# A change to a kernel

A Trainium2 kernel in Tile for eight cores. Each change is traced through the code before it is run; then its result is given, and at the end why.

## The inputs

From the reference program:

~~~python
D_MODEL = 4096
BATCH = 1
SEQ = 256
DEPTH = 1
CHUNK = 64
WINDOW = 128
WIN_CHUNKS = WINDOW // CHUNK
ATTN_HEAD_DIM = 128
ATTN_Q_HEADS = D_MODEL // 256
ATTN_KV_HEADS = ATTN_Q_HEADS // 4
ATTN_WIDTH = ATTN_Q_HEADS * ATTN_HEAD_DIM
KV_WIDTH = ATTN_KV_HEADS * ATTN_HEAD_DIM
HGRN_HEADS = D_MODEL // 256
HGRN_EXPAND = 128
HGRN_HEAD_V = 128
HGRN_WIDTH = HGRN_HEADS * HGRN_EXPAND
HGRN_V_WIDTH = HGRN_HEADS * HGRN_HEAD_V
SPLITS = (ATTN_WIDTH, KV_WIDTH, KV_WIDTH, ATTN_WIDTH,
          HGRN_WIDTH, HGRN_WIDTH, HGRN_V_WIDTH, HGRN_V_WIDTH,
          D_MODEL, D_MODEL)
N_IN = int(sum(SPLITS))
SPLIT_POINTS = tuple(int(p) for p in np.cumsum(SPLITS)[:-1])
EPS = 1e-6
kernel_name = "hybrid_swa_sink_hgrn2_gated_merge"
_drawn_inputs = setup_float32
def setup_float32(seed: int = 0) -> dict:
    key = jax.random.key(0)
    ks = jax.random.split(key, 10)
    f32 = jnp.float32
    x = jax.random.normal(ks[0], (BATCH, SEQ, D_MODEL), f32)
    norm_gain = 1.0 + 0.02 * jax.random.normal(ks[1], (DEPTH, D_MODEL), f32)
    w_in = jax.random.normal(ks[2], (DEPTH, D_MODEL, N_IN), f32) * D_MODEL ** -0.5
    attn_sinks = 0.5 * jax.random.normal(ks[3], (DEPTH, ATTN_Q_HEADS), f32)
    lb_logits = jax.random.normal(ks[4], (DEPTH + 1, HGRN_WIDTH), f32)
    hgrn_norm_gain = 1.0 + 0.02 * jax.random.normal(ks[5], (DEPTH, HGRN_V_WIDTH), f32)
    w_up_attn = jax.random.normal(ks[6], (DEPTH, ATTN_WIDTH, D_MODEL), f32) * ATTN_WIDTH ** -0.5
    w_up_hgrn = jax.random.normal(ks[7], (DEPTH, HGRN_V_WIDTH, D_MODEL), f32) * HGRN_V_WIDTH ** -0.5
    w_out = jax.random.normal(ks[8], (DEPTH, D_MODEL, D_MODEL), f32) * D_MODEL ** -0.5
    final_norm_gain = 1.0 + 0.02 * jax.random.normal(ks[9], (D_MODEL,), f32)
    return {"x": x, "norm_gain": norm_gain, "w_in": w_in, "attn_sinks": attn_sinks,
            "lb_logits": lb_logits, "hgrn_norm_gain": hgrn_norm_gain,
            "w_up_attn": w_up_attn, "w_up_hgrn": w_up_hgrn, "w_out": w_out,
            "final_norm_gain": final_norm_gain}
def setup_float32(seed=0):
    import zlib
    import numpy as np
    out = dict(_drawn_inputs(seed))
    spreads = {}
    factors = {'norm_gain': 5.871, 'attn_sinks': 8.0, 'hgrn_norm_gain': 8.0, 'final_norm_gain': 2.81}
    for name, (base, spread) in spreads.items():
        noise = np.random.default_rng([zlib.crc32(name.encode()), seed]).standard_normal(out[name].shape)
        drawn = base * np.exp(spread * noise) if base else spread * noise
        out[name] = __import__('jax').numpy.asarray(drawn.astype(out[name].dtype))
    for name, factor in factors.items():
        out[name] = (out[name] * factor).astype(out[name].dtype)
    return out
def setup_inputs():
    return {k: jnp.asarray(v).astype(jnp.bfloat16) for k, v in setup_float32(0).items()}
~~~

## The kernel

This version passes the check below.

~~~python
import numpy as np
import concourse.bass as bass
from concourse import mybir
from concourse.masks import make_identity
from concourse.libnrt import PhysicalAddress, get_dma_mask_from_physical, logical_to_physical_core_id
BF = mybir.dt.bfloat16
F32 = mybir.dt.float32
U8 = mybir.dt.uint8
ALU = mybir.AluOpType
ACT = mybir.ActivationFunctionType
AX = mybir.AxisListType
C8 = ("core_a", "core_b", "hbm")
EPS = 1e-6
SCALE = 128 ** -0.5
LEVELS = [64, 32, 16, 8, 4, 2, 1]
def input_shard_spec():
    return {
        "x": (None, None, C8),
        "norm_gain": (None, C8),
        "w_out": (None, None, C8),
        "final_norm_gain": (C8,),
        "attn_sinks": (None, C8),
        "lb_logits": (None, C8),
        "hgrn_norm_gain": (None, C8),
        "w_up_attn": (None, None, C8),
        "w_up_hgrn": (None, None, C8),
    }
def _level_masks():
    s = np.arange(128)[:, None]
    t = np.arange(128)[None, :]
    m = np.zeros((128, len(LEVELS) + 2, 64), np.uint8)
    for i, h in enumerate(LEVELS):
        right = (np.arange(128) // h) % 2 == 1
        m[:, i] = ((s // (2 * h) == t // (2 * h)) & ((s // h) % 2 == 0))[:, right]
    m[:, len(LEVELS):] = np.eye(128, dtype=np.uint8).reshape(128, 2, 64)
    return m
def kernel(tc, ins, outs):
    nc = tc.nc
    ET = mybir.EngineType
    SP, VE, SE, TE, PL = ET.SP, ET.DVE, ET.Activation, ET.PE, ET.Pool
    V, S, P, PE, SY = nc.vector, nc.scalar, nc.gpsimd, nc.tensor, nc.sync
    x = ins["x"][0]
    w_in = ins["w_in"][0]
    out = outs[0][0]
    pidv = V.partition_id()
    masks_d = nc.inline_tensor(_level_masks(), name="masks_d")
    G8 = [list(range(8))]
    with (
        tc.sbuf_pool(name="cst", bufs=1) as c,
        tc.sbuf_pool(name="strm", bufs=6) as strm,
        tc.sbuf_pool(name="tmp", bufs=2) as tmp,
        tc.psum_pool(name="pj", bufs=3) as pj,
        tc.psum_pool(name="sm", bufs=3) as smp,
        tc.psum_pool(name="po", bufs=2) as po,
    ):
        ev_kv = c.tile([128, 8, 256], BF, name="ev_kv")
        ev_a = c.tile([128, 8, 512], BF, tag="ev_a", name="ev_a")
        ev_b = c.tile([128, 8, 512], BF, tag="ev_b", name="ev_b")
        ev_y = [c.tile([128, 8, 256], BF, name=f"ev_y{j}") for j in range(4)]
        ev_o = [c.tile([128, 8, n + 2], BF, name=f"ev_o{t}") for t, n in enumerate((512, 262, 262))]
        ev_xa = c.tile([128, 2, 8, 256], BF, tag="ev_xa", name="ev_xa")
        ev_xb = c.tile([128, 8 * 514], BF, tag="ev_xb", name="ev_xb")
        ev_x = [ev_xa[:, 0], ev_xa[:, 1], ev_xb[:, 0:2048].rearrange("p (r n) -> p r n", r=8), ev_xb[:, 2048:4112].rearrange("p (r n) -> p r n", r=8)]
        shared = [ev_xa[:], ev_xb[:]] + [ev_kv[:], ev_a[:], ev_b[:]] + [e[:] for e in ev_y] + [e[:] for e in ev_o]
        ones_b = c.tile([128, 128], BF, name="ones_b")
        V.memset(ones_b[:], 1.0)
        prm = c.tile([4, 128], BF, name="prm")
        prm2 = c.tile([6, 128], BF, name="prm2")
        identb = c.tile([128, 128], BF, name="identb")
        xr = c.tile([128, 2, 512], BF, name="xr")
        xv = x.rearrange("(t p) d -> p t d", p=128)
        make_identity(nc, identb[:])
        wf = [strm.tile([128, 16, 256], BF, tag="w", name=f"wf{i}") for i in range(2)]
        wq = [strm.tile([128, 16, 256], BF, tag="w", name=f"wqb{i}") for i in range(2)]
        w_in_j = w_in.rearrange("(r j p) n -> j p r n", j=4, p=128)
        def hload(eng, pid, w, col, j, rs=((0, 4), (4, 8))):
            for r, re in rs:
                k = 8 * (j % 2)
                eng.dma_start(out=w[j // 2][:, k + r:k + re, :], in_=w_in_j[j][:, r:re, bass.ds(pid * 256 + col, 256)])
        def xt(k):
            return ev_x[k % 4][:, k // 4, 0:256]
        xres = c.tile([128, 2, 256], BF, name="xres")
        def wload_in(col, ncols, k0, nk, name, parts=1):
            t = strm.tile([128, nk, ncols], BF, tag="w", name=name)
            n = nk // parts
            for i in range(parts):
                k1 = k0 + n * i
                SY.dma_start(out=t[:, n * i:n * i + n, :], in_=w_in[128 * k1:128 * (k1 + n), bass.ds(col, ncols)].rearrange("(k p) n -> p k n", p=128))
            return t
        ones_f = c.tile([128, 128], F32, name="ones_f")
        P.memset(ones_f[:], 1.0)
        epsc = c.tile([128, 2], F32, name="epsc")
        P.memset(epsc[:, 0:1], EPS)
        P.memset(epsc[:, 1:2], 128 * EPS)
        warm = c.tile([128, 2], F32, name="warm")
        S.activation(warm[:], epsc[:], ACT.Sqrt)
        AT = c.tile([128, 4, 128], BF, name="AT")
        P.memset(AT[:], 0.0)
        vmix = c.tile([128, 2, 128], BF, name="vmix")
        P.memset(vmix[:], 0.0)
        masks = c.tile([128, len(LEVELS) + 2, 64], U8, name="masks")
        sinkb = c.tile([128, 2], BF, name="sinkb")
        gainT = c.tile([128, 4], F32, name="gainT")
        mine = [c.tile([128, 258 if j == 3 else 256], BF, name=f"mine{j}") for j in range(4)]
        fps = [po.tile([128, 256], F32, tag="o", name=f"fps{h}") for h in range(2)]
        qps = [pj.tile([128, 256], F32, tag="p", name=f"qps{h}") for h in range(2)]
        def load_gain():
            prm_ps = smp.tile([128, 4], BF, tag="s", name="prm_ps")
            PE.transpose(prm_ps[:], prm[:], identb[0:4, 0:4])
            V.tensor_copy(gainT[:], prm_ps[:])
        prmT = c.tile([128, 6], F32, name="prmT")
        def load_prm2():
            prm2_ps = smp.tile([128, 6], BF, tag="s", name="prm2_ps")
            PE.transpose(prm2_ps[:], prm2[:], identb[0:6, 0:6])
            V.tensor_copy(prmT[:], prm2_ps[:])
        RB = c.tile([128, 256], F32, name="RB")
        RBh = c.tile([128, 256], F32, name="RBh")
        def make_rb():
            rb_ps = smp.tile([128, 256], F32, tag="s", name="rb_ps")
            for i in range(2):
                PE.matmul(rb_ps[:], ones_b[:], dg[:, i, :, :].rearrange("p t n -> p (t n)"), start=i == 0, stop=i == 1)
            V.tensor_scalar(RBh[:], rb_ps[:], 0.5, None, ALU.mult)
            V.tensor_copy(RB[:], rb_ps[:])
        def proj_w(w0, w1, col, hooks={}):
            ps = pj.tile([128, 256], F32, tag="p", name="pj_ps")
            for k in range(32):
                if k in hooks:
                    hooks[k]()
                wt, kk = (w0, k) if w1 is None else ((w0, k) if k < 16 else (w1, k - 16))
                PE.matmul(ps[:], wt[:, kk, col:col + 128], xt(k), start=k == 0, stop=k == 31)
            return ps
        def wpair(col, name, parts=1):
            return [wload_in(col, 256, 0, 16, name + "0", parts), wload_in(col, 256, 16, 16, name + "1", parts)]
        with tc.collective(replica_groups=G8, shared_outs=shared, sems=16) as cc:
            def bcast(dst, src, i):
                n = cc.remote_dma_broadcast_einops(dst, src, remote_sem=cc.sems[i], repeat="R p f -> S p R f")
                cc.wait_inc(cc.sems[i], n, acquire=[dst])
            fg = tmp.tile([128, 2, 256], F32, tag="f2", name="fg", bufs=4)
            kb = c.tile([128, 2, 256], BF, name="kb")
            def f_evac():
                make_rb()
                ft = tmp.tile([128, 2, 256], F32, tag="f2", name="ft", bufs=4)
                for h in range(2):
                    V.tensor_tensor(ft[:, h, :], fps[h][:], RBh[:], ALU.mult)
                    S.activation(ft[:, h, :], ft[:, h, :], ACT.Tanh)
                    V.tensor_scalar(fg[:, h, :], ft[:, h, :], lc1[:, h:h + 1], lc2[:, h:h + 1], ALU.mult, ALU.add)
                    V.tensor_scalar(kb[:, h, :], fg[:, h, :], -1.0, 1.0, ALU.mult, ALU.add)
            def silu_evac(ps, z, r, h):
                V.tensor_tensor(z[:, h, :], ps[:], RBh[:], ALU.mult)
                th = tmp.tile([128, 256], F32, tag="th", name="th")
                S.activation(th[:], z[:, h, :], ACT.Tanh)
                V.scalar_tensor_tensor(r[:, h, :], th[:], 1.0, z[:, h, :], ALU.add, ALU.mult)
            def silu(col, name, dt, parts=1, hooks=({}, {})):
                w = wpair(col, "w" + name, parts)
                r = c.tile([128, 2, 256], dt, name="r" + name)
                z = tmp.tile([128, 2, 256], F32, tag="f2", name="z" + name, bufs=4)
                for h in range(2):
                    silu_evac(proj_w(w[0], w[1], 128 * h, hooks[h]), z, r, h)
                return r
            def x_piece(j):
                V.tensor_scalar(mine[j][:, 0:256], x_ps[j > 0][:, j, :], gainT[:, j:j + 1], None, ALU.mult)
                bcast(ev_x[j], mine[j][:], 12 + j)
            def head_mm(w, pss, j):
                for r4 in (0, 4):
                    for h in range(2):
                        for r in range(r4, r4 + 4):
                            PE.matmul(pss[h][:], w[j // 2][:, 8 * (j % 2) + r, 128 * h:128 * h + 128], ev_x[j][:, r, 0:256], start=j == 0 and r == 0, stop=j == 3 and r == 7)
            warm_ps = pj.tile([128, 128], F32, tag="p", name="warm_ps")
            def warm_up(n):
                for i in range(n):
                    PE.matmul(warm_ps[:], ones_b[:], ones_b[:], start=True, stop=True)
            with tc.manual_schedule(engines={TE, VE, SE, SP}):
                SY.dma_start(out=xr[:], in_=xv[:, :, :])
                SY.dma_start(out=prm[:], in_=ins["norm_gain"][0].rearrange("(k p) -> k p", p=128))
                SY.dma_start(out=masks[:], in_=masks_d[:, :, :])
                SY.dma_start(out=sinkb[:], in_=ins["attn_sinks"][:, :].to_broadcast([128, 2]))
                pida = S.partition_id()
                hload(S, pida, wf, 7168, 0)
                hload(S, pida, wq, 5120, 0, ((0, 2),))
                pid = SY.partition_id()
                S.dma_start(out=prm2[0:4, :], in_=ins["lb_logits"][:, :].rearrange("l (h p) -> (l h) p", p=128))
                S.dma_start(out=prm2[4:6, :], in_=ins["hgrn_norm_gain"][0].rearrange("(h p) -> h p", p=128))
                warm_up(22)
                load_gain()
                x_ps = [smp.tile([128, 4, 256], BF, tag="s", name=f"x_ps{i}") for i in range(2)]
                for j in range(4):
                    for t in range(2):
                        PE.transpose(x_ps[j > 0][:, j, 128 * t:128 * t + 128], xr[:, t, 128 * j:128 * j + 128], identb[:])
                x_piece(0)
                with nc.allow_low_precision(reason="the sum is kept in fp32 and rounded once when it is written"):
                    for t in range(2):
                        jk = tmp.tile([128, 512], BF, tag="jk", name="jk", bufs=1)
                        S.activation(jk[:], xr[:, t, :], ACT.Square, accum_out=mine[3][:, 256 + t:257 + t])
                V.tensor_copy(wq[0][:, 2, 0:1], mine[0][:, 0:1])
                hload(SY, pid, wq, 5120, 0, ((2, 4), (4, 8)))
                V.tensor_copy(wf[0][:, 8, 0:1], mine[0][:, 0:1])
                hload(SY, pid, wf, 7168, 1, ((0, 4),))
                warm_up(24)
                for j in range(4):
                    if j < 3:
                        V.tensor_copy(wf[(j + 1) // 2][:, 8 * ((j + 1) % 2) + 4, 0:1], ev_x[j][:, 0, 0:1])
                        x_piece(j + 1)
                        hload(SY, pid, wf, 7168, j + 1, ((4, 8),))
                        hload(SY, pid, wq, 5120, j + 1)
                        if j < 2:
                            hload(SY, pid, wf, 7168, j + 2, ((0, 4),))
                    if j == 2:
                        load_prm2()
                    head_mm(wf, fps, j)
                    if j < 3:
                        head_mm(wq, qps, j)
                ss = c.tile([128, 2], F32, name="ss")
                V.tensor_reduce(ss[:], ev_x[3][:, :, 256:258].rearrange("p r t -> p t r"), AX.X, ALU.add)
                rs = c.tile([128, 2], F32, name="rs")
                S.activation(rs[:], ss[:], ACT.Sqrt, bias=epsc[:, 0:1], scale=1.0 / 4096)
                V.reciprocal(rs[:], rs[:])
                dg = c.tile([128, 2, 2, 128], BF, name="dg")
                for t in range(2):
                    V.tensor_scalar(dg[:, 0, t, :], identb[:], rs[:, t:t + 1], None, ALU.mult)
                    V.scalar_tensor_tensor(dg[:, 1, t, :], identb[:], rs[:, t:t + 1], dg[:, 0, t, :], ALU.mult, ALU.subtract)
                hg = c.tile([128, 2], F32, name="hg")
                V.tensor_scalar(hg[:], prmT[:, 4:6], 128.0 ** 0.5, None, ALU.mult)
                lb = c.tile([128, 2], F32, name="lb")
                V.tensor_tensor(lb[:], prmT[:, 2:4], prmT[:, 0:2], ALU.subtract)
                S.activation(lb[:], lb[:], ACT.Exp)
                V.tensor_scalar(lb[:], lb[:], 1.0, None, ALU.add)
                V.reciprocal(lb[:], lb[:])
                V.tensor_scalar(lb[:], lb[:], 2.0 ** -63, None, ALU.max)
                lc1 = c.tile([128, 2], F32, name="lc1")
                V.tensor_scalar(lc1[:], lb[:], -0.5, 0.5, ALU.mult, ALU.add)
                lc2 = c.tile([128, 2], F32, name="lc2")
                V.tensor_tensor(lc2[:], lb[:], lc1[:], ALU.add)
            with tc.manual_schedule(engines={TE, SP}):
                f_evac()
                head_mm(wq, qps, 3)
                qb = c.tile([128, 2, 256], BF, name="rqb")
                zq = tmp.tile([128, 2, 256], F32, tag="f2", name="zqb", bufs=4)
                for h in range(2):
                    silu_evac(qps[h], zq, qb, h)
                gl = tmp.tile([128, 2, 256], F32, tag="f2", name="gl", bufs=4)
                S.activation(gl[:], fg[:], ACT.Ln)
                Gc = c.tile([128, 2, 256], F32, name="Gc")
                for h in range(2):
                    V.tensor_tensor_scan(Gc[:, h, :], ones_f[:, 0:1].to_broadcast([128, 256]), gl[:, h, :], 0.0, ALU.mult, ALU.add)
                w = wpair(pid * 256 + 9216, "wi", 4)
                Vh = c.tile([128, 2, 256], BF, name="Vh")
                pss = [pj.tile([128, 256], F32, tag="p", name="pj_ps") for t in range(2)]
                for k4 in range(8):
                    for t in range(2):
                        for k in range(4 * k4, 4 * k4 + 4):
                            PE.matmul(pss[t][:], xt(k)[:, 128 * t:128 * t + 128], w[k // 16][:, k % 16, :], start=k == 0, stop=k == 31)
                for t in range(2):
                    V.tensor_scalar(Vh[:, t, :], pss[t][:], rs[:, t:t + 1], None, ALU.mult)
                Gf = Gc[:].rearrange("p h t -> p (h t)")
                kf_ = kb[:].rearrange("p h t -> p (h t)")
                qf_ = qb[:].rearrange("p h t -> p (h t)")
                AXc = c.tile([128, 2, 128], BF, name="AXc")
                osq = c.tile([128, 2, 256], BF, name="osq")
                oun = c.tile([128, 2, 256], F32, name="oun")
                def level(li):
                    h = ([128] + LEVELS + [0])[li]
                    if h:
                        nb = 512 // (2 * h)
                        Gv = Gf.rearrange("p (b u) -> p b u", u=2 * h)
                        D = tmp.tile([128, nb, 2 * h], F32, tag="D", name="D")
                        V.tensor_tensor(D[:], Gv, Gv[:, :, h - 1:h].to_broadcast([128, nb, 2 * h]), ALU.subtract)
                        E = tmp.tile([128, nb, 2 * h], BF, tag="E", name="E")
                        S.activation(E[:, :, h:], D[:, :, h:], ACT.Exp)
                        S.activation(E[:, :, :h], D[:, :, :h], ACT.Exp, scale=-1.0)
                        T = tmp.tile([128, nb, 2 * h], BF, tag="T", name="T", bufs=3)
                        V.tensor_tensor(T[:, :, h:], E[:, :, h:], qf_.rearrange("p (b u) -> p b u", u=2 * h)[:, :, h:], ALU.mult)
                        V.tensor_tensor(T[:, :, :h], E[:, :, :h], kf_.rearrange("p (b u) -> p b u", u=2 * h)[:, :, :h], ALU.mult)
                        L = R = T[:].rearrange("p b u -> p (b u)")
                    else:
                        L, R = kf_, qf_
                    if h == 128:
                        aps = smp.tile([128, 2, 128], F32, tag="s", name="ax_ps")
                        for hd in range(2):
                            PE.matmul(aps[:, hd, :], L[:, 256 * hd:256 * hd + 128], R[:, 256 * hd + 128:256 * hd + 256], start=True, stop=True)
                        V.tensor_copy(AXc[:], aps[:])
                    elif h:
                        nbi = 64 // h
                        aps = smp.tile([128, 4, nbi, h], F32, tag="s", name="al_ps")
                        for i in range(4):
                            PE.matmul(aps[:, i], L[:, 128 * i:128 * i + 128], T[:, nbi * i:nbi * i + nbi, h:], start=True, stop=True)
                        mk = masks[:, li - 1, :].rearrange("p (b u) -> p b u", u=h).unsqueeze(1).to_broadcast([128, 4, nbi, h])
                        V.copy_predicated(AT[:].rearrange("p i (b u) -> p i b u", u=2 * h)[:, :, :, h:], mk, aps[:])
                    else:
                        aps = smp.tile([128, 4, 128], F32, tag="s", name="al_ps")
                        for i in range(4):
                            PE.matmul(aps[:, i, :], L[:, 128 * i:128 * i + 128], R[:, 128 * i:128 * i + 128], start=True, stop=True)
                        mk = masks[:, len(LEVELS):, :].rearrange("p a b -> p (a b)").unsqueeze(1).to_broadcast([128, 4, 128])
                        V.copy_predicated(AT[:], mk, aps[:])
                def h_out():
                    o_ps = smp.tile([128, 2, 256], F32, tag="s", name="o_ps")
                    for hd in range(2):
                        hs = slice(128 * hd, 128 * hd + 128)
                        PE.matmul(o_ps[:, hd, 0:128], Vh[:, 0, hs], AT[:, 2 * hd, :], start=True, stop=True)
                        PE.matmul(o_ps[:, hd, 128:256], Vh[:, 1, hs], AT[:, 2 * hd + 1, :], start=True, stop=False)
                        PE.matmul(o_ps[:, hd, 128:256], Vh[:, 0, hs], AXc[:, hd, :], start=False, stop=True)
                    S.activation(osq[:], o_ps[:], ACT.Square)
                    V.tensor_copy(oun[:], o_ps[:])
                def h_norm():
                    n_ps = smp.tile([128, 512], F32, tag="s", name="n_ps")
                    PE.matmul(n_ps[:], ones_b[:], osq[:].rearrange("p h t -> p (h t)"), start=True, stop=True)
                    rn = tmp.tile([128, 2, 256], F32, tag="f2", name="rn", bufs=4)
                    S.activation(rn[:].rearrange("p h t -> p (h t)"), n_ps[:], ACT.Ln, bias=epsc[:, 1:2])
                    S.activation(rn[:], rn[:], ACT.Exp, scale=-0.5)
                    V.tensor_tensor(oun[:], oun[:], rn[:], ALU.mult)
                w = wpair(pid * 256, "wq", 2)
                qa = c.tile([128, 2, 256], BF, name="qa")
                for h in range(2):
                    ps = proj_w(w[0], w[1], 128 * h, {k: (lambda l=3 * h + n: level(l)) for n, k in enumerate((4, 14, 24))})
                    V.tensor_tensor(qa[:, h, :], ps[:], RB[:], ALU.mult)
                wkv = wload_in(pid % 2 * 512 + pid // 2 * 128 + 2048, 128, 0, 32, "wkv", 2)
                kvm = c.tile([128, 256], BF, name="kvm")
                ps = proj_w(wkv, None, 0, {2: lambda: level(6), 12: lambda: level(7), 22: lambda: level(8)})
                V.tensor_tensor(kvm[:], ps[:], RB[:], ALU.mult)
                bcast(ev_kv[:], kvm[:], 0)
                vt = c.tile([128, 2, 128], BF, name="vt")
                prb = c.tile([128, 4, 128], BF, name="prb")
                pT = c.tile([128, 4, 128], BF, name="pT")
                oa = c.tile([128, 2, 256], F32, name="oa")
                def att1():
                    kv = c.tile([128, 2, 256], BF, name="kv")
                    V.tensor_copy(kv[:], ev_kv[:, bass.ds(pidv // 2 * 2, 2), :])
                    v_ps = smp.tile([128, 2, 128], BF, tag="s", name="v_ps")
                    for t in range(2):
                        PE.transpose(v_ps[:, t, :], kv[:, 1, 128 * t:128 * t + 128], identb[:])
                    V.tensor_copy(vt[:], v_ps[:])
                    V.tensor_copy(vmix[0:64, :, :], v_ps[0:64, :, :])
                    V.tensor_copy(vmix[64:128, 1, :], v_ps[64:128, 0, :])
                    s_ps = smp.tile([128, 4, 128], F32, tag="s", name="s_ps")
                    for hd in range(2):
                        for t in range(2):
                            PE.matmul(s_ps[:, 2 * hd + t, :], qa[:, hd, 128 * t:128 * t + 128], kv[:, 0, 128 * t:128 * t + 128], start=True, stop=True)
                    for hd in range(2):
                        PE.matmul(s_ps[0:64, 2 * hd + 1, 64:128], qa[:, hd, 128:192], kv[:, 0, 64:128], start=True, stop=True)
                    for hd in range(2):
                        V.memset(s_ps[0:64, 2 * hd, 64:128], -1e30)
                    mx = c.tile([128, 4], F32, name="mx")
                    V.tensor_reduce(mx[:], s_ps[:], AX.X, ALU.max)
                    sk = sinkb[:].unsqueeze(2).to_broadcast([128, 2, 2])
                    nm = c.tile([128, 4], F32, name="nm")
                    V.scalar_tensor_tensor(nm[:].rearrange("p (h t) -> p h t", h=2), mx[:].rearrange("p (h t) -> p h t", h=2), SCALE, sk, ALU.mult, ALU.max)
                    V.tensor_scalar(nm[:], nm[:], -1.0, None, ALU.mult)
                    pr = tmp.tile([128, 4, 128], F32, tag="f2", name="pr", bufs=4)
                    den = c.tile([128, 4], F32, name="den")
                    for i in range(4):
                        S.activation(pr[:, i, :], s_ps[:, i, :], ACT.Exp, bias=nm[:, i:i + 1], scale=SCALE, accum_out=den[:, i:i + 1])
                    es = c.tile([128, 4], F32, name="es")
                    V.tensor_tensor(es[:].rearrange("p (h t) -> p h t", h=2), sk, nm[:].rearrange("p (h t) -> p h t", h=2), ALU.add)
                    S.activation(es[:], es[:], ACT.Exp)
                    V.tensor_tensor(den[:], den[:], es[:], ALU.add)
                    V.reciprocal(den[:], den[:])
                    V.tensor_tensor(prb[:], pr[:], den[:].unsqueeze(2).to_broadcast([128, 4, 128]), ALU.mult)
                def att2():
                    pT_ps = smp.tile([128, 4, 128], BF, tag="s", name="pT_ps")
                    for i in range(4):
                        PE.transpose(pT_ps[:, i, :], prb[:, i, :], identb[:])
                    V.tensor_copy(pT[:], pT_ps[:])
                def att3():
                    oa_ps = smp.tile([128, 2, 256], F32, tag="s", name="oa_ps")
                    for hd in range(2):
                        for t in range(2):
                            PE.matmul(oa_ps[:, hd, 128 * t:128 * t + 64], vmix[:, t, :], pT[:, 2 * hd + t, 0:64], start=True, stop=True)
                            PE.matmul(oa_ps[:, hd, 128 * t + 64:128 * t + 128], vt[:, t, :], pT[:, 2 * hd + t, 64:128], start=True, stop=True)
                    V.tensor_copy(oa[:], oa_ps[:])
                za = silu(pid * 256 + 3072, "za", F32, 1, ({2: h_out, 22: h_norm}, {}))
                zb = silu(pid * 256 + 11264, "zb", F32, 1, ({24: att1}, {}))
                aT = c.tile([128, 512], BF, name="aT")
                def attn_done():
                    att3()
                    V.tensor_tensor(aT[:].rearrange("p (h t) -> p h t", h=2), oa[:], za[:], ALU.mult)
                    bcast(ev_a[:], aT[:], 1)
                bT = c.tile([128, 512], BF, name="bT")
                for hd in range(2):
                    V.scalar_tensor_tensor(bT[:, 256 * hd:256 * hd + 256], zb[:, hd, :], hg[:, hd:hd + 1], oun[:, hd, :], ALU.mult, ALU.mult)
                bcast(ev_b[:], bT[:], 2)
                tg = [c.tile([128, 4, 256], F32, name=f"tg{i}") for i in range(2)]
                for i, base in enumerate((13312, 17408)):
                    for q in range(2):
                        w = wpair(pid * 512 + (base + 256 * q), f"wg{i}{q}")
                        for h in range(2):
                            ps = proj_w(w[0], w[1], 128 * h, ({16: att2}, {4: attn_done})[h] if i + q == 0 else {})
                            V.tensor_tensor(tg[i][:, 2 * q + h, :], ps[:], RBh[:], ALU.mult)
                            S.activation(tg[i][:, 2 * q + h, :], tg[i][:, 2 * q + h, :], ACT.Tanh)
            if True:
                fgain = c.tile([128, 2, 256], BF, name="fgain")
                V.tensor_copy(fgain[:, 0, 0:1], tg[0][:, 1, 0:1])
                V.tensor_copy(xres[:, 0, 0:1], tg[0][:, 1, 0:1])
                SY.dma_start(out=fgain[:], in_=ins["final_norm_gain"][:].rearrange("(o h n) -> o h n", o=1, h=2).to_broadcast([128, 2, 256]))
                SY.dma_start(out=xres[:], in_=xv[:, 0, :].rearrange("p (h n) -> p h n", h=2))
                xr2 = c.tile([128, 2, 256], BF, name="xr2")
                V.tensor_copy(xr2[:, 0, 0:1], tg[0][:, 1, 0:1])
                fgh = c.tile([128, 256], BF, name="fgh")
                for h in range(2):
                    SY.dma_start(out=xr2[64 * h:64 * h + 64, :, :], in_=x[128:256, 256 * h:256 * h + 256].rearrange("(i t) n -> t i n", i=2))
                    V.tensor_scalar(fgh[64 * h:64 * h + 64, :], fgain[64 * h:64 * h + 64, h, :], 0.5, None, ALU.mult)
                V.tensor_scalar(xr2[:], xr2[:], 2.0, None, ALU.mult)
                pair = c.tile([128, 128], BF, name="pair")
                for h in range(2):
                    V.tensor_tensor(pair[:, 64 * h:64 * h + 64], identb[:, 0:64], identb[:, 64:128], ALU.add)
                wup = []
                wua = c.tile([128, 2, 8, 512], BF, tag="xr", name="wua")
                for q in range(2):
                    V.tensor_copy(wua[:, q, 0, 0:1], bT[:, 0:1])
                for i, nme in enumerate(("w_up_attn", "w_up_hgrn")):
                    for q in range(2):
                        t = wua[:, q] if i == 0 else strm.tile([128, 8, 512], BF, tag="w", name=f"wup{i}{q}")
                        SY.dma_start(out=t if i == 0 else t[:], in_=ins[nme][0][1024 * q:1024 * q + 1024, :].rearrange("(k p) n -> p k n", p=128))
                        wup.append(t)
                wo = []
                wov = ins["w_out"][0].rearrange("(r j p) n -> j p r n", j=4, p=128)
                for j in range(4):
                    t = c.tile([128, 8, 512], BF, tag="ev_x" + "ab"[j - 2], name=f"wo{j}") if j >= 2 else strm.tile([128, 8, 512], BF, tag="w", name=f"wo{j}")
                    SY.dma_start(out=t[:], in_=wov[j])
                    wo.append(t)
            for j in range(4):
                pab = []
                for i, ev in enumerate((ev_a, ev_b)):
                    ps = pj.tile([128, 256], F32, tag="p", name="up_ps")
                    for k in range(16):
                        PE.matmul(ps[:], wup[2 * i + k // 8][:, k % 8, 128 * j:128 * j + 128], ev[:, k // 2, 256 * (k % 2):256 * (k % 2) + 256], start=k == 0, stop=k == 15)
                    pab.append(ps)
                t1 = tmp.tile([128, 256], F32, tag="t1", name="t1")
                V.scalar_tensor_tensor(t1[:], tg[0][:, j, :], 1.0, pab[0][:], ALU.add, ALU.mult)
                t2 = tmp.tile([128, 256], F32, tag="t2", name="t2")
                V.scalar_tensor_tensor(t2[:], tg[1][:, j, :], 1.0, pab[1][:], ALU.add, ALU.mult)
                ym = c.tile([128, 256], BF, name=f"ym{j}")
                V.tensor_tensor(ym[:], t1[:], t2[:], ALU.add)
                bcast(ev_y[j][:], ym[:], 3 + j)
            S.activation(warm[:], tg[1][:, 3, 0:2], ACT.Sqrt, bias=epsc[:, 0:1], scale=0.0)
            def to_rank0(*sends):
                for arm in tc.SwitchCoreId([PL]):
                    me = arm.logical % 8
                    first = arm.logical - me
                    phys = [logical_to_physical_core_id(first + r, arm.node_id_4) for r in range(8)]
                    routes = [get_dma_mask_from_physical(p, phys[0]) for p in phys]
                    root = PhysicalAddress.from_phys(phys[0], node_id=arm.node_id_4)
                    for dst, i, c0, c1 in sends:
                        if me:
                            P.memset(dst[:, 1:, c0:c1], 0.0)
                    for dst, i, c0, c1 in sends:
                        if me:
                            cc.remote_dma(dst[:, me, c0:c1], dst[:, 0, c0:c1], remote_sem=cc.sems[i], pid=root.pnc, routing_id=root.rid, dma_engine_mask=routes[me])
                        else:
                            cc.wait_inc(cc.sems[i], sum(bin(m).count("1") for m in routes[1:]), acquire=[dst[:, 1:, c0:c1]])
            for t in (1, 2):
                P.memset(ev_o[t][:, 0, 0:4], 0.0)
                P.memset(ev_o[t][:, 0, 260:264], 0.0)
            st = c.tile([128, 3], F32, name="st")
            ops = {}
            def out_part(i, c0, cn, js):
                if i not in ops:
                    ops[i] = po.tile([128, cn], F32, tag="o", name=f"out_ps{i}")
                for j in js:
                    for r in range(8):
                        PE.matmul(ops[i][:], ev_y[j][:, r, 0:128], wo[j][:, r, c0:c0 + cn], start=j == 0 and r == 0, stop=j == 3 and r == 7)
            def out_full(i):
                c0 = 256 * i
                xn = c.tile([128, 256], F32, name=f"xn{i}")
                V.scalar_tensor_tensor(xn[:], ops[i][:], 0.5, xres[:, i, :], ALU.mult, ALU.add)
                jk = tmp.tile([128, 256], BF, tag="jk", name="jk3", bufs=1)
                with nc.allow_low_precision(reason="the sum is kept in fp32 and rounded once when it is written"):
                    S.activation(jk[:], xn[:], ACT.Square, accum_out=ev_o[0][:, 0, 512 + i:513 + i])
                V.tensor_tensor(ev_o[0][:, 0, c0:c0 + 256], xn[:], fgain[:, i, :], ALU.mult)
                to_rank0((ev_o[0], 7 + i, c0, c0 + 256 + 2 * i))
            def out_half(i, t, c0, cn):
                ps = po.tile([128, cn], F32, tag="o", name=f"out_ps{i}")
                fused = i == 4
                if fused:
                    for h in range(2):
                        PE.matmul(ps[64 * h:64 * h + 64, :], identb[:, 64 * h:64 * h + 64], xr2[:, t - 1, c0:c0 + cn], start=True, stop=False)
                for j in range(4):
                    for r in range(8):
                        for h in range(2):
                            PE.matmul(ps[64 * h:64 * h + 64, :], ev_y[j][:, r, 64 + 64 * t:128 + 64 * t], wo[j][:, r, 256 * h + c0:256 * h + c0 + cn], start=not fused and j == 0 and r == 0, stop=j == 3 and r == 7)
                src = ps
                if not fused:
                    src = c.tile([128, cn], F32, name=f"xn{i}")
                    V.tensor_tensor(src[:], ps[:], xr2[:, t - 1, c0:c0 + cn], ALU.add)
                q = 260 if c0 else 3
                jk = tmp.tile([128, cn], BF, tag="jk", name="jk3", bufs=1)
                with nc.allow_low_precision(reason="the sum is kept in fp32 and rounded once when it is written"):
                    S.activation(jk[:], src[:], ACT.Square, scale=0.5, accum_out=ev_o[t][:, 0, q:q + 1])
                V.tensor_tensor(ev_o[t][:, 0, 4 + c0:4 + c0 + cn], src[:], fgh[:, c0:c0 + cn], ALU.mult)
                return ev_o[t], 7 + i, 4 + c0 if c0 else 0, 264 if c0 else 4 + cn
            def rstd(t, src):
                S.activation(st[:, t:t + 1], src, ACT.Sqrt, bias=epsc[:, 0:1], scale=1.0 / 4096)
                V.reciprocal(st[:, t:t + 1], st[:, t:t + 1])
            def finish0():
                V.tensor_reduce(st[:, 0:1], ev_o[0][:, :, 512:514], AX.XY, ALU.add)
                rstd(0, st[:, 0:1])
                ob = c.tile([128, 2, 8, 256], BF, tag="ev_a", name="ob0")
                for h in range(2):
                    V.tensor_scalar(ob[:, h, :, :], ev_o[0][:, :, 256 * h:256 * h + 256], st[:, 0:1], None, ALU.mult)
                    (S if h else SY).dma_start(out=out[0:128, :].rearrange("p (r h n) -> h p r n", r=8, h=2)[h], in_=ob[:, h, :, :])
            tots = {}
            def total(t, q, start, stop):
                if start:
                    tots[t] = smp.tile([128, 1], F32, tag="s", name=f"tot{t}")
                for r in range(8):
                    PE.matmul(tots[t][:], pair[:], ev_o[t][:, r, q:q + 1], start=start and r == 0, stop=stop and r == 7)
            def finish(t):
                rstd(t, tots[t][:])
                ob = c.tile([128, 8, 256], BF, tag=f"tg{t - 1}", name=f"ob{t}")
                dst = out[64 + 64 * t:128 + 64 * t, :].rearrange("t (r h n) -> h t r n", r=8, h=2)
                for h in range(2):
                    V.tensor_scalar(ob[64 * h:64 * h + 64], ev_o[t][64 * h:64 * h + 64, :, 4:260], st[64 * h:64 * h + 64, t:t + 1], None, ALU.mult)
                    (S if h and t == 2 else SY).dma_start(out=dst[h], in_=ob[64 * h:64 * h + 64])
            with tc.manual_schedule(engines={TE, VE, SE, SP}):
                out_part(0, 0, 256, (0, 1, 2))
                out_part(1, 256, 256, (0,))
                out_part(0, 0, 256, (3,))
                out_full(0)
                out_part(1, 256, 256, (1, 2, 3))
                out_full(1)
                finish0()
                to_rank0(out_half(2, 1, 0, 256))
                to_rank0(out_half(3, 2, 0, 192), out_half(4, 2, 192, 64))
                total(1, 3, True, True)
                finish(1)
                total(2, 3, True, False)
                total(2, 260, False, True)
                finish(2)
~~~

## The check

Each version is built for the chip and then run in the instruction-level simulator with its race detector on. The run must end, and the outputs must be finite and agree with the reference within bounds. A version can fail by a data race, a semaphore race, a deadlock, NaN or inf, wrong values, a read of memory that it has not written, or a refusal by the build. The simulator fills memory that was never written with NaN and refuses most reads of bytes that still belong to an earlier tile. Tile gives a tile its slot at its first write; tiles of one tag take their slots in the order in which the code first writes them, while other ready work may be reordered; a deadlock over slots is found when the kernel is built. The race detector takes semaphore waits and drains, with what follows from them, as order. Queue order serves between TensorE's matmuls and transposes, except in the row-tile case below; on another engine it does not order a compute instruction's write after an earlier compute instruction's read, whatever the distance. It also counts as data races, when nothing orders them, two engines on one PSUM bank and 32-partition quadrant, reads included; two matmuls from different row tiles of one tiling mode into one bank and quadrant; and two Pool instructions in which different Q7 cores both read or both write the same 16 partitions, the cores being counted from each operand's start partition. A wait on an engine's compute instruction covers its earlier compute instructions. Most reads of SBUF or PSUM bytes last written under another tensor's name are refused, padding included.

## Change 1, to the kernel above

~~~diff
--- before.py
+++ after.py
@@ -17,8 +17,6 @@
     return {
         "x": (None, None, C8),
         "norm_gain": (None, C8),
-        "w_out": (None, None, C8),
-        "final_norm_gain": (C8,),
         "attn_sinks": (None, C8),
         "lb_logits": (None, C8),
         "hgrn_norm_gain": (None, C8),
@@ -61,7 +59,8 @@
         ev_xa = c.tile([128, 2, 8, 256], BF, tag="ev_xa", name="ev_xa")
         ev_xb = c.tile([128, 8 * 514], BF, tag="ev_xb", name="ev_xb")
         ev_x = [ev_xa[:, 0], ev_xa[:, 1], ev_xb[:, 0:2048].rearrange("p (r n) -> p r n", r=8), ev_xb[:, 2048:4112].rearrange("p (r n) -> p r n", r=8)]
-        shared = [ev_xa[:], ev_xb[:]] + [ev_kv[:], ev_a[:], ev_b[:]] + [e[:] for e in ev_y] + [e[:] for e in ev_o]
+        xa = c.tile([128, 2, 8, 512], BF, tag="xrw", name="xa")
+        shared = [ev_xa[:], ev_xb[:], xa[:, 1]] + [ev_kv[:], ev_a[:], ev_b[:]] + [e[:] for e in ev_y] + [e[:] for e in ev_o]
         ones_b = c.tile([128, 128], BF, name="ones_b")
         V.memset(ones_b[:], 1.0)
         prm = c.tile([4, 128], BF, name="prm")
@@ -131,7 +130,7 @@
             return ps
         def wpair(col, name, parts=1):
             return [wload_in(col, 256, 0, 16, name + "0", parts), wload_in(col, 256, 16, 16, name + "1", parts)]
-        with tc.collective(replica_groups=G8, shared_outs=shared, sems=16) as cc:
+        with tc.collective(replica_groups=G8, shared_outs=shared, sems=17) as cc:
             def bcast(dst, src, i):
                 n = cc.remote_dma_broadcast_einops(dst, src, remote_sem=cc.sems[i], repeat="R p f -> S p R f")
                 cc.wait_inc(cc.sems[i], n, acquire=[dst])
@@ -191,6 +190,8 @@
                     for t in range(2):
                         jk = tmp.tile([128, 512], BF, tag="jk", name="jk", bufs=1)
                         S.activation(jk[:], xr[:, t, :], ACT.Square, accum_out=mine[3][:, 256 + t:257 + t])
+                for d in range(4):
+                    S.activation(xa[:, 0, 2 * d:2 * d + 2, :].rearrange("p q (t n) -> p q t n", t=2), xr[:].rearrange("p t (q n) -> p q t n", q=2), ACT.Copy)
                 V.tensor_copy(wq[0][:, 2, 0:1], mine[0][:, 0:1])
                 hload(SY, pid, wq, 5120, 0, ((2, 4), (4, 8)))
                 V.tensor_copy(wf[0][:, 8, 0:1], mine[0][:, 0:1])
@@ -317,6 +318,7 @@
                 ps = proj_w(wkv, None, 0, {2: lambda: level(6), 12: lambda: level(7), 22: lambda: level(8)})
                 V.tensor_tensor(kvm[:], ps[:], RB[:], ALU.mult)
                 bcast(ev_kv[:], kvm[:], 0)
+                cc.wait_inc(cc.sems[16], cc.remote_dma_broadcast_einops(xa[:, 1], xa[:, 0], remote_sem=cc.sems[16], rearrange="R P S F -> S P R F"), acquire=[xa[:, 1]])
                 vt = c.tile([128, 2, 128], BF, name="vt")
                 prb = c.tile([128, 4, 128], BF, name="prb")
                 pT = c.tile([128, 4, 128], BF, name="pT")
@@ -385,24 +387,29 @@
                             ps = proj_w(w[0], w[1], 128 * h, ({16: att2}, {4: attn_done})[h] if i + q == 0 else {})
                             V.tensor_tensor(tg[i][:, 2 * q + h, :], ps[:], RBh[:], ALU.mult)
                             S.activation(tg[i][:, 2 * q + h, :], tg[i][:, 2 * q + h, :], ACT.Tanh)
+            def mycols(ap):
+                return ap.rearrange("p (h n) -> p h n", h=2)[:, :, bass.ds(pid * 256, 256)]
             if True:
                 fgain = c.tile([128, 2, 256], BF, name="fgain")
                 V.tensor_copy(fgain[:, 0, 0:1], tg[0][:, 1, 0:1])
-                V.tensor_copy(xres[:, 0, 0:1], tg[0][:, 1, 0:1])
-                SY.dma_start(out=fgain[:], in_=ins["final_norm_gain"][:].rearrange("(o h n) -> o h n", o=1, h=2).to_broadcast([128, 2, 256]))
-                SY.dma_start(out=xres[:], in_=xv[:, 0, :].rearrange("p (h n) -> p h n", h=2))
+                SY.dma_start(out=fgain[:], in_=mycols(ins["final_norm_gain"][:].unsqueeze(0)).to_broadcast([128, 2, 256]))
                 xr2 = c.tile([128, 2, 256], BF, name="xr2")
-                V.tensor_copy(xr2[:, 0, 0:1], tg[0][:, 1, 0:1])
+                xs2 = c.tile([128, 2, 256], BF, name="xs2")
+                for h in range(2):
+                    V.tensor_copy(xres[:, h:h + 1, :], xa[:, 1, bass.ds(pidv // 2 + 4 * h, 1), 0:256])
+                    V.tensor_copy(xs2[:, h:h + 1, :], xa[:, 1, bass.ds(pidv // 2 + 4 * h, 1), 256:512])
                 fgh = c.tile([128, 256], BF, name="fgh")
                 for h in range(2):
-                    SY.dma_start(out=xr2[64 * h:64 * h + 64, :, :], in_=x[128:256, 256 * h:256 * h + 256].rearrange("(i t) n -> t i n", i=2))
+                    for i in range(2):
+                        SY.dma_start(out=xr2[64 * h:64 * h + 64, i, :], in_=xs2[64 * i:64 * i + 64, h, :])
+                for h in range(2):
                     V.tensor_scalar(fgh[64 * h:64 * h + 64, :], fgain[64 * h:64 * h + 64, h, :], 0.5, None, ALU.mult)
                 V.tensor_scalar(xr2[:], xr2[:], 2.0, None, ALU.mult)
                 pair = c.tile([128, 128], BF, name="pair")
                 for h in range(2):
                     V.tensor_tensor(pair[:, 64 * h:64 * h + 64], identb[:, 0:64], identb[:, 64:128], ALU.add)
                 wup = []
-                wua = c.tile([128, 2, 8, 512], BF, tag="xr", name="wua")
+                wua = c.tile([128, 2, 8, 512], BF, tag="xrw", name="wua")
                 for q in range(2):
                     V.tensor_copy(wua[:, q, 0, 0:1], bT[:, 0:1])
                 for i, nme in enumerate(("w_up_attn", "w_up_hgrn")):
@@ -411,10 +418,11 @@
                         SY.dma_start(out=t if i == 0 else t[:], in_=ins[nme][0][1024 * q:1024 * q + 1024, :].rearrange("(k p) n -> p k n", p=128))
                         wup.append(t)
                 wo = []
-                wov = ins["w_out"][0].rearrange("(r j p) n -> j p r n", j=4, p=128)
+                wov = ins["w_out"][0].rearrange("(r j p) (h n) -> j p r h n", j=4, p=128, h=2)
                 for j in range(4):
                     t = c.tile([128, 8, 512], BF, tag="ev_x" + "ab"[j - 2], name=f"wo{j}") if j >= 2 else strm.tile([128, 8, 512], BF, tag="w", name=f"wo{j}")
-                    SY.dma_start(out=t[:], in_=wov[j])
+                    for h in range(2):
+                        SY.dma_start(out=t[:, :, 256 * h:256 * h + 256], in_=wov[j][:, :, h, bass.ds(pid * 256, 256)])
                     wo.append(t)
             for j in range(4):
                 pab = []
@@ -495,7 +503,7 @@
                 ob = c.tile([128, 2, 8, 256], BF, tag="ev_a", name="ob0")
                 for h in range(2):
                     V.tensor_scalar(ob[:, h, :, :], ev_o[0][:, :, 256 * h:256 * h + 256], st[:, 0:1], None, ALU.mult)
-                    (S if h else SY).dma_start(out=out[0:128, :].rearrange("p (r h n) -> h p r n", r=8, h=2)[h], in_=ob[:, h, :, :])
+                    (S if h else SY).dma_start(out=out[0:128, 2048 * h:2048 * h + 2048], in_=ob[:, h, :, :].rearrange("p r n -> p (r n)"))
             tots = {}
             def total(t, q, start, stop):
                 if start:
@@ -505,10 +513,10 @@
             def finish(t):
                 rstd(t, tots[t][:])
                 ob = c.tile([128, 8, 256], BF, tag=f"tg{t - 1}", name=f"ob{t}")
-                dst = out[64 + 64 * t:128 + 64 * t, :].rearrange("t (r h n) -> h t r n", r=8, h=2)
-                for h in range(2):
-                    V.tensor_scalar(ob[64 * h:64 * h + 64], ev_o[t][64 * h:64 * h + 64, :, 4:260], st[64 * h:64 * h + 64, t:t + 1], None, ALU.mult)
-                    (S if h and t == 2 else SY).dma_start(out=dst[h], in_=ob[64 * h:64 * h + 64])
+                dst = out[64 + 64 * t:128 + 64 * t, :].rearrange("t (h n) -> h t n", h=2)
+                for eng, r0, r1 in ((SY, 0, 4), (SY if t == 1 else S, 4, 8)):
+                    V.tensor_scalar(ob[:, r0:r1, :], ev_o[t][:, r0:r1, 4:260], st[:, t:t + 1], None, ALU.mult)
+                    eng.dma_start(out=dst[:, :, 256 * r0:256 * r1], in_=ob[:, r0:r1, :].rearrange("p r n -> p (r n)"))
             with tc.manual_schedule(engines={TE, VE, SE, SP}):
                 out_part(0, 0, 256, (0, 1, 2))
                 out_part(1, 256, 256, (0,))
~~~

### Trace

1. Hunks in order.
 - Shard spec: `w_out` and `final_norm_gain` are no longer split, so every core gets them whole, as it already gets `w_in`.
 - New tile `xa` [128,2,8,512] BF, tag "xrw"; `xa[:, 1]` joins `shared`.
 - `sems=17`.
 - Four ACT copies of `xr` into `xa[:, 0]`, in the first manual region.
 - A new exchange `xa[:, 0]` -> `xa[:, 1]` on `cc.sems[16]`, after the kv broadcast.
 - `mycols`; `fgain` loaded with a `pid` offset; `xres` and a new `xs2` copied by VectorE from `xa[:, 1]`; `xr2` filled from `xs2` by four SBUF-to-SBUF DMAs; `wua` moves from tag "xr" to "xrw".
 - `wo{j}` loaded as two 256-column halves.
 - `finish0` and `finish` store with another column order, and `finish` splits by r instead of by h.

2. Column map. Core c now owns columns 256c..256c+255 (h=0) and 2048+256c.. (h=1). `wov` is "(r j p) (h n) -> j p r h n". Its rows are 512r+128j+p as before, which match `ev_y[j][:, r]`, since `w_up_*` is still split 512 columns per core. `wov[j][:, :, h, bass.ds(pid * 256, 256)]` is [128,8,256], and so is `t[:, :, 256 * h:256 * h + 256]`. At pid=7 the end is 1792+256=2048, the extent of n. `out_part(1, 256, ...)` reads `wo[..., 256:512]`, the h=1 half. The map closes.

3. Residual map. Core s holds x columns 512s..512s+511. Column 256c lies in core c//2, half c%2. Column 2048+256c lies in core 4+c//2, half c%2. The copies for d=0 write `xa[:, 0, 0:2, :]`, d=1 writes 2:4, d=3 writes 6:8. Index 2d+q holds `xr[:, t, 256q:256q+256]` for both t. Destination S therefore gets half S%2, which is the half it needs. All 8×512 elements are written before the send. Each operand is [128,2,2,256], a partition dim and three free dims, legal for ScalarE in SBUF. `xr` is already loaded, since the squares before these copies read it.

4. Exchange. "R P S F -> S P R F" has source [P,S,F] = [128,8,512] per rank and destination [P,R,F] = [128,8,512]. Slot r of `xa[:, 1]` then holds rank r's piece. VectorE reads slots `pidv // 2 + 4 * h`: core 0 reads 0 and 4, core 5 reads 2 and 6, core 7 reads 3 and 7, all inside 8. Elements 0:256 are t=0 (rows 0-127) and 256:512 are t=1. `xres[:, h:h + 1, :]` and the source are both [128,1,256]. The map closes. How the helper lowers `rearrange=` is left out.

5. Semaphore. Earlier indices are 0, 1, 2, 3..6, 7..11 and 12..15. Index 16 is used once and lies inside 17. Its wait takes the count returned by the send. Could another increment meet it? None names `sems[16]`. Every core issues the same send, whose source depends only on early ACT work, so no cross-core wait cycle arises.

6. Slot "xrw". `xa` is 2·8·512·2 = 16384 bytes and so is `wua`. `wua` is first written by `V.tensor_copy(wua[:, q, 0, 0:1], bT[:, 0:1])`, after the four VectorE reads of `xa[:, 1]` in code, so the order of the tag is xa then wua. The reads follow `acquire=[xa[:, 1]]`, whose full count shows that all peers' pieces have landed. No later remote write into the slot exists.
 Does `wua` half 0 overwrite `xa[:, 0]` while this core's own send is still reading it? The arrival wait concerns incoming data, not outgoing reads. The release of `xa` must cover the send as an accessor. Tile releases a tile after all its accessors, and the send names `xa[:, 0]` as its source. The local completion inside the helper is left out; no printed line breaks the order. This stays a risk.

7. Space, since 16384+2048 replaces 16384 and `xs2` adds 1024. Pool `c`, bytes per partition:
 - shared tiles: 4096+8192+8192+16384+16672+8192+8224 = 69952; with xrw 86336;
 - `ones_b`, `prm`, `prm2`, `identb` 1024, `xr` 2048, `xres` 1024, `ones_f` 512, `epsc` and `warm` 64, `AT` 1024, `vmix` 512, `masks` 576, `sinkb` and `gainT` 64, `mine` 2080, `prmT` 32, `RB` and `RBh` 2048: 97344;
 - `kb` 1024, `ss` and `rs` 64, `dg` 1024, four small 128, `rqb` 1024, `Gc` 2048, `Vh` 1024, `AXc` 512, `osq` 1024, `oun` 2048: 107264;
 - `qa` 1024, `kvm` 512, `vt` 512, `prb` 1024, `pT` 1024, `oa` 2048, `kv` 1024, four small 128, `rza` and `rzb` 4096, `aT` and `bT` 2048, `tg` 8192: 128896;
 - `fgain`, `xr2`, `xs2` 3072, `fgh` 512, `pair` 256, `ym` 2048, `st` 32, `xn0`..`xn3` 3840: 138656.
 `strm` is 6·8192 = 49152. `tmp` is f2 8192, th 2048, jk 1024, D 4096, E 2048, T 3072, t1 and t2 4096: 24576. The total is 212384. The Trainium skill's SBUF page leaves about 208 KiB = 212992. It fits with a few hundred bytes over, if nothing unseen takes more.

8. `xr2`. The old load gave xr2[64h+t, i] = x[128+64i+t, columns h]. The new DMAs copy `xs2[64 * i:64 * i + 64, h, :]` to `xr2[64 * h:64 * h + 64, i, :]`: the same element. All four (h,i) blocks are written before `V.tensor_scalar(xr2[:], ...)` reads them. Both sides are [64,256] with partitions in dim 0. `fgain` is [1,4096] -> [1,2,2048] -> [1,2,256], broadcast to 128 rows, and its DMA is on SP, which owns `pid`. The dropped dummy writes to `xres` and `xr2` only delayed loads; real producers now order both.

9. Stores. Rank 0 holds `ev_o[0][:, r, 256h+n]` = column 2048h+256r+n. `out[0:128, 2048 * h:2048 * h + 2048]` takes (r n) of `ob[:, h]`, both [128,2048]. Correct.
 In `finish(t)`, partition 64h+tt, slot r is row 64+64t+tt, column 2048h+256r+n. `dst[:, :, 256 * r0:256 * r1]` is [2,64,1024], and the source `ob[:, r0:r1, :]` is [128,1024]. Element orders agree: h outer, row, then n. Could the shapes be refused? The DMA page says that k is taken from both patterns' slowest dims, here 2 and 128, so likely the two need not be equal. The SBUF side keeps its partitions in dim 0, which avoids that page's warning on later dims stepping partitions. Whether the builder demands equal shapes is not printed; this is the other risk. r0 = 0 and 4 cover all 8 slots.

10. `finish` scalars: `st[:, t:t + 1]` over 128 partitions is written by `rstd` from `tots[t]`, 128 rows through `pair`. Both halves of `ob` are written before their stores. No PSUM access is added.

11. Weighing: no printed line yields a certain fault; data maps, counts, slot order and space close. The riskiest new access is the reuse of `xa` by `wua`, closed by the release after all accessors and by `acquire=[xa[:, 1]]`. Next come the unequal DMA shapes and the few hundred spare bytes, both of which would show as a refusal. The forecast is a pass.

Verdict before the run: it passes the check (chance of passing: 66 in 100).

### Result

The version passed the check.

## Why change 1 passed

A near version deadlocked:

~~~text
concourse.bass_interp.DeadlockException: Deadlock detected!
Tile xr_132 (needed by I-175, InstDMACopy from kernel.py::172) is waiting for a slot of tag 'xr' (without tag= or offset=, a tile's tag is its name) of pool 'cst' (bufs=1); all of that tag's slots are held by xa_126.
If the tiles on a line above must be live at the same time, raise bufs= for their tag or give some of them another tag.
Core 0, ins I-176, InstDMACopy from kernel.py::173 deadlocked waiting for instruction I-175, InstDMACopy from kernel.py::172 to start in instruction I-176
[cut]
~~~

From that version to this one:

~~~diff
--- before.py
+++ after.py
@@ -60,5 +60,5 @@
         ev_xb = c.tile([128, 8 * 514], BF, tag="ev_xb", name="ev_xb")
         ev_x = [ev_xa[:, 0], ev_xa[:, 1], ev_xb[:, 0:2048].rearrange("p (r n) -> p r n", r=8), ev_xb[:, 2048:4112].rearrange("p (r n) -> p r n", r=8)]
-        xa = c.tile([128, 2, 8, 512], BF, tag="xr", name="xa")
+        xa = c.tile([128, 2, 8, 512], BF, tag="xrw", name="xa")
         shared = [ev_xa[:], ev_xb[:], xa[:, 1]] + [ev_kv[:], ev_a[:], ev_b[:]] + [e[:] for e in ev_y] + [e[:] for e in ev_o]
         ones_b = c.tile([128, 128], BF, name="ones_b")
@@ -410,5 +410,5 @@
                     V.tensor_tensor(pair[:, 64 * h:64 * h + 64], identb[:, 0:64], identb[:, 64:128], ALU.add)
                 wup = []
-                wua = c.tile([128, 2, 8, 512], BF, tag="xr", name="wua")
+                wua = c.tile([128, 2, 8, 512], BF, tag="xrw", name="wua")
                 for q in range(2):
                     V.tensor_copy(wua[:, q, 0, 0:1], bT[:, 0:1])
~~~

The place most likely to break is the slot of `xa`. It is a 16384-byte tile that must be live together with `xr`: the ScalarE copies read `xr[:]` and write `xa[:, 0, ...]`, and `xa[:, 1]` is listed in `shared`. The line that keeps it right is `xa = c.tile([128, 2, 8, 512], BF, tag="xrw", name="xa")`.

`xr` has no tag, so its tag is its name, and pool `cst` has `bufs=1`. In the near version `xa` carried `tag="xr"`. The message says that `xr_132`, needed by the DMA I-175, waits for a slot of tag 'xr' and that all are held by `xa_126`. Likely the listing in `shared` gave `xa` its slot when the collective was opened, before `xr` was loaded. `xa` cannot be released before its copies, which need `xr`: a cycle. The rule, one slot per tag with the name as default tag, comes from the message.

Under "xrw" only `wua` follows `xa`. Its first write, `V.tensor_copy(wua[:, q, 0, 0:1], bT[:, 0:1])`, comes after the last reads of `xa[:, 1]`, which `acquire=[xa[:, 1]]` guards. In the kernel before the change, `wua` could share "xr" because `xr` was finished by then.

The trace in hindsight. Step 6 decided it: "xrw" holds only `xa`, then `wua`. It did not ask why `xa` may not share with `xr`, the near version's fault.

Step 7 states the change in space rightly with "16384+2048 replaces 16384": before, "xr" was one slot of 16384 bytes for both `xr` and `wua`; now it is 2048 and "xrw" adds 16384. Its sum already counts both; recounted, it stands at 212384 against about 208 KiB.

Steps 4, 6 and 9 left doubts on left-out lines: the `rearrange=` lowering, the local end of the send, and the unequal DMA shapes. The result settles all three, and the space, for the build and the simulator; a chip was not run.

To carry over. When a new tile is given an existing tag in a pool with `bufs=1`, check that no other tile of that tag, including one whose tag is only its name, must be live with it. A tile listed in `shared_outs` may hold its slot early.
